# A change to a kernel

A Trainium2 kernel in raw Bass. Each change is traced through the code before it is run; then its result is given, and at the end why.

## The inputs

From the reference program:

~~~python
D_MODEL = 1024
BATCH = 1
SEQ = 256
DEPTH = 2
N_MIXERS = 2
N_POOL_LAYERS = (DEPTH + 1) // 2
N_ATTN_LAYERS = DEPTH // 2
POOL_WINDOWS = (2, 4, 8, 16)
POOL_GROUPS = len(POOL_WINDOWS)
POOL_CH = D_MODEL // POOL_GROUPS
ATTN_PATTERNS = ((128, 1), (512, 4), (2048, 16))
N_ATTN_GROUPS = len(ATTN_PATTERNS)
HEAD_DIM = 64
N_HEADS = D_MODEL // HEAD_DIM
Q_BLOCK = 128
N_EXPERTS = 64
TOP_K = 8
N_EXPERT_GROUPS = 8
TOPK_GROUPS = 4
D_EXPERT = 256
D_SHARED = 256
ROUTED_SCALE = 2.5
EXPERT_ROWS = 256
ALPHA = (2 * DEPTH) ** 0.25
BETA = (8 * DEPTH) ** -0.25
LN_EPS = 1e-5
kernel_name = "hybrid_pool_dilated_attn_moe_deepnorm"
F32 = jnp.float32
_drawn_inputs = setup_inputs
def setup_inputs(seed: int = 0) -> dict:
    key = jax.random.key(seed)
    ks = jax.random.split(key, 22)
    D = D_MODEL
    def nrm(k, shape, std):
        return jax.random.normal(k, shape, F32) * std
    return {
        "x": nrm(ks[0], (BATCH, SEQ, D), 1.0),
        "c": nrm(ks[1], (BATCH, D), 1.0),
        "ada_w": nrm(ks[2], (DEPTH, D, 6 * D), 0.2 * D ** -0.5),
        "ada_b": nrm(ks[3], (DEPTH, 6 * D), 0.02),
        "pool_w_in": nrm(ks[4], (N_POOL_LAYERS, D, D), D ** -0.5),
        "pool_w_grp": nrm(ks[5], (N_POOL_LAYERS, POOL_GROUPS, POOL_CH, POOL_CH), POOL_CH ** -0.5),
        "pool_scale": 1.0 + nrm(ks[6], (N_POOL_LAYERS, D), 0.1),
        "pool_w_out": nrm(ks[7], (N_POOL_LAYERS, D, D), BETA * D ** -0.5),
        "attn_w_in": nrm(ks[8], (N_ATTN_LAYERS, D, N_ATTN_GROUPS * 3 * D), D ** -0.5),
        "attn_w_out": nrm(ks[9], (N_ATTN_LAYERS, D, D), BETA * D ** -0.5),
        "ln1_g": 1.0 + nrm(ks[10], (DEPTH, D), 0.05),
        "ln1_b": nrm(ks[11], (DEPTH, D), 0.02),
        "router_w": nrm(ks[12], (DEPTH, D, N_EXPERTS), D ** -0.5),
        "router_b": nrm(ks[13], (DEPTH, N_EXPERTS), 0.01),
        "exp_w_gu": nrm(ks[14], (DEPTH, N_EXPERTS, D, 2 * D_EXPERT), D ** -0.5),
        "exp_w_down": nrm(ks[15], (DEPTH, N_EXPERTS, D_EXPERT, D), BETA * D_EXPERT ** -0.5),
        "sh_w_gu": nrm(ks[16], (DEPTH, D, 2 * D_SHARED), D ** -0.5),
        "sh_w_down": nrm(ks[17], (DEPTH, D_SHARED, D), BETA * D_SHARED ** -0.5),
        "ln2_g": 1.0 + nrm(ks[18], (DEPTH, D), 0.05),
        "ln2_b": nrm(ks[19], (DEPTH, D), 0.02),
    }
def setup_inputs(seed=0):
    import zlib
    import numpy as np
    out = dict(_drawn_inputs(seed))
    spreads = {}
    factors = {}
    for name, (base, spread) in spreads.items():
        noise = np.random.default_rng([zlib.crc32(name.encode()), seed]).standard_normal(out[name].shape)
        drawn = base * np.exp(spread * noise) if base else spread * noise
        out[name] = __import__('jax').numpy.asarray(drawn.astype(out[name].dtype))
    for name, factor in factors.items():
        out[name] = (out[name] * factor).astype(out[name].dtype)
    return out
~~~

## The kernel

This version passes the check below. Parts that the changes do not touch are left out, as marked.

~~~python
import math
from contextlib import ExitStack
import numpy as np
import concourse.bass as bass
from concourse import mybir
F32 = mybir.dt.float32
F32R = mybir.dt.float32r
BF16 = mybir.dt.bfloat16
I32 = mybir.dt.int32
ALU = mybir.AluOpType
ACT = mybir.ActivationFunctionType
AX = mybir.AxisListType
P = 128
D = 1024
KD = D // P
T = 256
TT = T // P
LAYERS = 2
MODS = 6
SH1, SC1, G2, G1, SH2, SC2 = range(MODS)
SOURCE = {SH1: 0, SC1: 1, G1: 2, SH2: 3, SC2: 4, G2: 5}
# ... lines 22 to 25 left out
HD = 64
# ... lines 27 to 45 left out
HALF = 512
UNIT = 2048
UNITS = 12
OUTSIDE = 1e30
C_ID, C_TRI, C_SLOT, C_LOW = 0, 128, 256, 320
C_SEL, C_ONE = 384, 385
C_WORDS = 386
# ... lines 53 to 59 stand in the diff
    c = np.zeros((P, C_WORDS), np.float32)
    c[:, C_ID:C_ID + P] = np.eye(P)
# ... lines 62 to 89 left out
        self.engine, self.sem, self.n = engine, sem, 0
# ... lines 91 to 94 left out
    def settle(self):
        self.engine.wait_ge(self.sem, self.n)
def build(nc, a, out):
    ctx = ExitStack()
    with ctx:
        def sb(name, shape, dt=F32):
            return ctx.enter_context(nc.sbuf_tensor(name, shape, dt))
        def sem(name):
            return ctx.enter_context(nc.semaphore(name))
# ... lines 104 to 109 left out
        hT = sb("h_transposed", [P, KD, T])
        lnp = sb("norm_gain_bias", [P, 2, D])
        cst = sb("constants", [P, C_WORDS])
        cbf = sb("constants_bf16", [P, 2 * P], BF16)
        ident2 = sb("identity_twice", [P, E])
        acc = sb("modulation_sums", [P, 2, HALF])
        cols = sb("columns", [P, COL_WORDS])
        scale = sb("h_scale", [P, 4, KD])
        shiftc = sb("h_shift", [P, 4, KD])
        unused = sb("unused", [P, 1])
        modc = sb("scale_plus_one", [P, 4])
        rb = sb("router_bias", [P, E])
        csil = sb("condition_silu", [P, KD])
        crep = sb("condition_repeated", [P, KD, 32])
# ... lines 124 to 149 left out
        PS = ctx.enter_context(nc.psum_tensor("psum", [P, 8, HALF], F32))
        ident = cst[:, C_ID:C_ID + P]
        trib, onesb = (cbf[:, n * P:(n + 1) * P] for n in range(2))
        BGU, BD, BG = 4, 5, 7
        def phase(name, byte, shape, dt=F32):
            return nc.alloc_sbuf_tensor_at(name, shape, dt, offset=arena + 4 * UNITS * UNIT + byte)
        def in_route(name, n, shape, dt=F32):
# ... lines 157 to 164 left out
        def in_weights(name, unit, shape, dt=F32, byte=0):
# ... lines 166 to 173 left out
        hfs = phase("h_parts", 16384, [P, 2, TT, KD, P], F32R)
# ... lines 175 to 184 left out
        more_sums = phase("more_modulation_sums", 8192, [P, 2, HALF])
# ... lines 186 to 195 left out
        distT = in_weights("distances", 11, [P, TT, HALF])
        pT = in_weights("probabilities_T", 11, [P, TT, HALF], byte=4096)
        def units(u0, n):
# ... lines 199 to 205 stand in the diff
            at = ada_place[n]
            if at == "S":
                return slots0
            if at == "X":
                return ada_late
            return units(at, 2).rearrange("p (k n) -> p k n", k=KD)
        def loaded(n):
            return ada_in[ada_place[n]], 16 * ada_place[:n + 1].count(ada_place[n])
        def sum_bank(n):
            return 3 if n >= 17 else 2 if n == 16 else (6, 7, 4, 5)[n - 12] if n >= 12 else 6 + n % 2
# ... lines 216 to 229 stand in the diff
            return units(3 * s + 2, 1).rearrange("p (k n) -> p k n", k=KH)
# ... lines 231 to 237 left out
        def proj_banks(n):
            return slice(4 + 2 * (n % 2), 6 + 2 * (n % 2))
        def is_query(n):
# ... lines 241 to 255 stand in the diff
        y_ready = sem("mixer_or_experts_ready")
        y_read = sem("y_read")
        var_ready, dev_ready, stat_ready, norm_ready = sem("var_ready"), sem("dev_ready"), sem("stat_ready"), sem("norm_ready")
        x_ready = [sem(f"x_ready{t}") for t in range(TT)]
        lnp_in, rw_in, rb_in = sem("lnp_in"), sem("rw_in"), sem("rb_in")
        hi_ready, lo_ready = sem("hi_ready"), sem("lo_ready")
# ... lines 262 to 264 left out
        sh_gu, sh_silu, sh_h, sh_T, sh_HT, sh_dn = (sem(n) for n in ("sh_gu", "sh_silu", "sh_h", "sh_T", "sh_HT", "sh_dn"))
# ... lines 266 to 317 left out
            return 17 + h // 2 if h % 2 == 0 and 2 <= h <= 10 else ADA_SLICES - 1 if h == HEADS - 2 else None
# ... lines 319 to 331 stand in the diff
            return (4, 5, 1, 3)[g]
        def tokens_in(v, ks, t):
            return v[:, ks].rearrange("p k (r i) -> p k r i", r=4)[:, :, :, t * 32:(t + 1) * 32]
# ... lines 335 to 343 left out
        def gain(engine, ops, step, n, tiles=range(TT)):
# ... lines 345 to 350 left out
            for t in tiles:
# ... lines 352 to 354 left out
                ops.tensor_tensor(x[:, t], x[:, t], lnp[:, 1], ALU.add).then_inc(x_ready[t], 1)
            for t in tiles:
                engine.wait_ge(x_ready[t], n + 1)
        def slice_lower(ops, n):
            ops.tensor_tensor(wr[n % 3][:, 1], slice_w(n), wr[n % 3][:, 0].bitcast(F32), ALU.subtract).then_inc(w_lo, 1)
        @block.sync
        def _(sp):
            def load_ada(n):
# ... lines 363 to 395 stand in the diff
            def experts(L):
# ... lines 397 to 399 left out
                def load_gu(e, s):
# ... lines 401 to 414 stand in the diff
                load_gu(3, 3)
# ... lines 416 to 482 left out
        def _(pool):
            step = Steps(pool, pool_steps)
            G = nc.gpsimd
            def load_norm(n):
                L, s = n // 2, n % 2
                for i, name in enumerate((f"ln{s + 1}_g", f"ln{s + 1}_b")):
                    pool.dma_start(lnp[:, i, :], a[name][L][None, :].broadcast_to([P, D])).then_inc(lnp_in, 16)
# ... lines 490 to 492 left out
                pool.dma_start(rb[:, :], a["router_b"][L][None, :].broadcast_to([P, E])).then_inc(rb_in, 16)
# ... lines 494 to 510 stand in the diff
                    G.tensor_tensor(hsh[:, t], hsh[:, t], sgs[:, t], ALU.mult).then_inc(sh_h, 1)
# ... lines 512 to 523 stand in the diff
            gain(pool, G, step, 0)
# ... lines 525 to 543 left out
        def _(act):
            copy = nc.scalar.copy
            act.wait_ge(cols_in, 16)
            nc.scalar.activation(csil[:, :], cols[:, COL_COND:COL_COND + KD], ACT.Silu).then_inc(cond_ready, 1)
            def ada_copy(n):
                act.wait_ge(ada_mm, ON_PE.index(n) + 1)
                if sums_free(n):
                    act.wait_ge(sum_mm, sums_free(n))
                copy(sums(n), PS[:, sum_bank(n), :]).then_inc(ada_copied, 1)
            def modulated(m, t, half, mms):
                act.wait_ge(hT_mm, mms)
                for k in range(4 * half, 4 * half + 4):
# ... lines 556 to 569 stand in the diff
                    copy(u[:, t, half * HALF:(half + 1) * HALF], PS[:, u_bank(half, t), :]).then_inc(u_act, 1)
            for g in range(4):
                act.wait_ge(z_mm, g + 1)
                copy(zT[:, 2 * g:2 * g + 2, :], PS[:, z_bank(g), :].rearrange("p (k t) -> p k t", k=2)).then_inc(z_act, 1)
            for k in range(KD):
                act.wait_ge(y1_mm, k // 2 + 1)
                nc.scalar.activation(y1T[:, k, :], PS[:, y1_bank(k // 2), (k % 2) * T:(k % 2 + 1) * T], ACT.Copy,
                                     scale=cols[:, COL_POOL + k:COL_POOL + k + 1]).then_inc(y1_act, 1)
            def load_sqrt():
                nc.scalar.activation(unused[:, :], cst[:, C_ONE:C_ONE + 1], ACT.Sqrt)
            def norm(n, tiles=range(TT)):
                for t in tiles:
                    deviation_root(n, t)
                    normalised(n, t)
# ... lines 584 to 586 left out
            def normalised(n, t):
                act.wait_ge(stat_ready, TT * n + t + 1)
                nc.scalar.activation(x[:, t, :], tmp[:, t, :], ACT.Identity, bias=shift[:, t:t + 1],
                                     scale=rstd[:, t:t + 1]).then_inc(norm_ready, 1)
            def moe(L):
                lo = loops[L]
                m = 2 * L + 1
                def slots_act(b, k, bank):
                    return nc.scalar.activation(XgT[b][:, k, :], PS[:, bank, :], ACT.Identity,
                                                bias=shiftc[:, m, k:k + 1], scale=scale[:, m, k:k + 1])
                def high(t):
                    copy(hfs[:, 0, t], x[:, t].rearrange("p (q k) -> p k q", k=KD)).then_inc(hi_ready, 1)
                def shared_parts(t):
                    act.wait_ge(sh_gu, TT * L + t + 1)
# ... lines 601 to 607 stand in the diff
                    nc.scalar.activation(score[:, :, :], PS[:, BGU, T:T + TT * E].rearrange("p (t e) -> p t e", t=TT), ACT.Sigmoid).then_inc(sig_ready, 1)
# ... lines 609 to 627 stand in the diff
                    act.wait_ge(sum_read, 24)
                    modulated(m, 0, 0, 4 * m + 1)
                    normalised(2, 1)
                    act.wait_ge(norm_ready, TT * 2 + 2)
# ... lines 632 to 636 left out
                    nc.scalar.activation(unused[:, :], cst[:, C_ONE:C_ONE + 1], ACT.Silu)
                    shared_T(0)
# ... lines 639 to 647 stand in the diff
                nw = act.value_load(waves[0:1, 0:1], min_val=1, max_val=T // SLOTS)
                with act.Fori(0, nw) as w:
                    with act.Fori(0, NO // 2) as g:
                        for i in range(8):
                            n = (w * (NO // 2) + g) * 8 + i
                            act.wait_ge(lo.gu_mm, n + 1)
                            nc.scalar.activation(sg[:, :], PS[:, BGU, 0:HID], ACT.Silu).then_inc(lo.silu, 1)
# ... lines 655 to 659 left out
                            for half in range(2):
                                act.wait_ge(lo.dn_mm, n * 2 + (half + 1))
                                nc.scalar.activation(yw[:, 0, half * HALF:(half + 1) * HALF], PS[:, BD + half, :], ACT.Copy,
                                                     scale=wslot[:, 0:1]).then_inc(lo.yh, 1)
# ... lines 664 to 738 left out
        def _(dve):
# ... lines 740 to 748 left out
            def gemv(n, part=None):
                if part in (None, 0):
                    dve.wait_ge(*loaded(n))
                    dve.wait_ge(sum_mm, sums_free(n))
                for k in range(KD) if part is None else range(4 * part, 4 * part + 4):
                    if k == 0:
                        last = V.tensor_scalar(sums(n), ada_w(n)[:, 0, :], csil[:, 0:1], None, ALU.mult)
                    else:
                        last = V.scalar_tensor_tensor(sums(n), ada_w(n)[:, k, :], csil[:, k:k + 1], sums(n),
                                                      ALU.mult, ALU.add)
                    if k == KD - 1:
                        last.then_inc(ada_acc, 1)
                    else:
                        step(last)
                        step.settle()
            def ada_final(n):
                dve.wait_ge(sum_mm, n + 1)
                L, kind = ada_slice[n]
                half = ada_half(n)
                if kind in (G1, G2):
# ... lines 769 to 771 left out
                    V.scalar_tensor_tensor(g, PS[:, sum_bank(n), :], 1.0, g, ALU.add, ALU.add).then_inc(sum_read, 1)
                    return
                m = stage_of(n)
                ks = slice(4 * half, 4 * half + 4)
                at = COL_BIAS + (2 * m + (kind in (SH1, SH2))) * KD + 4 * half
# ... lines 777 to 788 stand in the diff
                    V.tensor_tensor(shiftc[:, m, ks], modc[:, :], cols[:, at + KD:at + KD + 4], ALU.mult).then_inc(sum_read, 1)
                else:
                    dve.wait_ge(sum_read, n)
                    step(V.tensor_tensor(shiftc[:, m, ks], shiftc[:, m, ks], bias, ALU.add))
                    step.settle()
                    V.tensor_tensor(shiftc[:, m, ks], total, shiftc[:, m, ks], ALU.add).then_inc(sum_read, 1)
            def modulated(m, t, half, mms):
                dve.wait_ge(hT_mm, mms)
                for k in range(4 * half, 4 * half + 4):
# ... lines 798 to 816 stand in the diff
                count = 2 * TT * n + 2 * t + b + 1
                dve.wait_ge(y_ready, count)
                V.tensor_tensor(y, y, gate[:, n % 2, c], ALU.mult).then_inc(y_read, 1)
# ... lines 820 to 828 left out
            def deviation(n, t):
                dve.wait_ge(dev_ready, TT * n + t + 1)
                step(V.reciprocal(rstd[:, t:t + 1], rstd[:, t:t + 1]))
                step.settle()
                V.scalar_tensor_tensor(shift[:, t:t + 1], mv[:, t, 0:1], -1.0, rstd[:, t:t + 1], ALU.mult, ALU.mult).then_inc(stat_ready, 1)
            def norm(n):
# ... lines 835 to 841 left out
                if n == 0:
# ... lines 843 to 858 stand in the diff
                V.tensor_tensor(sel[:, :, :], score[:, :, :], bc_t(rb[:, :]), ALU.add).then_inc(sel_used, 1)
# ... lines 860 to 894 left out
                step.settle()
# ... lines 896 to 904 stand in the diff
                step.settle()
# ... lines 906 to 940 left out
            def moe(L):
# ... lines 942 to 945 left out
                def lower_h(t):
                    dve.wait_ge(hi_ready, TT * L + t + 1)
# ... lines 948 to 958 stand in the diff
                slot_matrix(lo, 0, 0)
                dve.wait_ge(sh_gu, TT * (L + 1))
                slot_matrix(lo, 1, OCT)
                V.memset(negmax[:, :], 0.0).then_inc(lo.h, 1)
# ... lines 963 to 968 stand in the diff
                        for i in range(8):
                            n = (w * (NO // 2) + g) * 8 + i
                            dve.wait_ge(lo.silu, n + 1)
                            V.tensor_tensor(hx[:, :], sg[:, :], PS[:, BGU, HID:2 * HID], ALU.mult).then_inc(lo.h, 1)
# ... lines 973 to 1096 left out
        def _(pe):
            mm = nc.tensor.matmul
            def ada(n):
                pe.wait_ge(*loaded(n))
                if bank_read(n):
                    pe.wait_ge(sum_read, bank_read(n))
                for k in range(KD):
                    cg = 32 * (k % 4)
                    last = mm(PS[cg:cg + 32, sum_bank(n), :], crep[:, k, :], ada_w(n)[:, k, :], start=k < 4, stop=k >= 4, tile_position=(0, cg))
                last.then_inc(ada_mm, 1)
            def ada_sum(n):
                on_pe = n in ON_PE
                if on_pe:
                    pe.wait_ge(ada_copied, ON_PE.index(n) + 1)
                else:
                    pe.wait_ge(ada_acc, ON_DVE.index(n) + 1)
                if bank_read(n):
                    pe.wait_ge(sum_read, bank_read(n))
                one = cst[:, C_SEL:C_SEL + 1] if on_pe else cst[:, C_ONE:C_ONE + 1]
                if ada_slice[n][1] in (G1, G2):
                    mm(PS[:, sum_bank(n), :], one.broadcast_to([P, P]), sums(n), start=True, stop=True).then_inc(sum_mm, 1)
                    return
                for k in range(4):
                    last = mm(PS[:, sum_bank(n), k:k + 1], sums(n)[:, k * P:(k + 1) * P], one, start=True, stop=True)
                last.then_inc(sum_mm, 1)
            def transpose_h(m, t):
                if m:
                    pe.wait_ge(norm_ready, TT * (m - 1) + t + 1)
                for k in range(KD):
                    chunk = hT_chunk(m, t, k)
                    if m == 2:
                        chunk = chunk.rearrange("p (r i) -> p i r", r=4)
# ... lines 1129 to 1165 stand in the diff
                    pe.wait_ge(u_act, g + 2)
# ... lines 1167 to 1180 left out
            for t in range(TT):
                for half in range(2):
                    for k in range(KD):
                        if t == 0 and half == 0:
                            pe.wait_ge(y1_act, max(k + 1, 2))
                            pe.wait_ge(wout_in[k // 4], 16)
# ... lines 1187 to 1192 stand in the diff
                lo = loops[L]
                m = 2 * L + 1
                def router():
                    pe.wait_ge(hT_act, (4, 17)[L])
                    pe.wait_ge(hT_dve, (4, 13)[L])
                    pe.wait_ge(rw_in, 16 * (L + 1))
                    for k in range(KD):
                        r = slice(k % 2 * E, (k % 2 + 1) * E)
                        last = mm(PS[r, BGU, 0:T], rw[:, k, :], hT[:, k, :], start=k < 2, stop=k >= KD - 2, tile_position=(0, k % 2 * E))
                    last.then_inc(logits_T_mm, 1)
                    pe.wait_ge(logits_T, L + 1)
                    for t in range(TT):
                        last = mm(PS[:, BGU, T + t * E:T + (t + 1) * E], lgT[:, t * P:(t + 1) * P], ident2[:, :], start=True, stop=True)
                    last.then_inc(logits_mm, 1)
                def shared_up(t, ks=range(KD)):
                    pe.wait_ge(shw_in, 32 * (L + 1))
                    for k in ks:
                        last = mm(PS[:, shared_bank(L, t), :], hT[:, k, t * P:(t + 1) * P], gu_w(3)[:, k, :], start=k == 0, stop=k == KD - 1)
                    if k == KD - 1:
                        last.then_inc(sh_gu, 1)
                def ranks():
                    pe.wait_ge(mask_ready, L + 1)
                    mm(PS[:, BGU, 0:E], trib, maskb[:, 0], start=True, stop=True)
                    mm(PS[:, BGU, E:2 * E], onesb, maskb[:, 0], start=True, stop=False)
                    mm(PS[:, BGU, E:2 * E], trib, maskb[:, 1], start=False, stop=True)
                    mm(PS[:, BGU, 2 * E:3 * E], onesb, maskb[:, 0], start=True, stop=False)
                    mm(PS[:, BGU, 2 * E:3 * E], onesb, maskb[:, 1], start=False, stop=True).then_inc(rank_mm, 1)
                def shared_transposes(t):
                    pe.wait_ge(sh_h, TT * L + t + 1)
                    for k in range(KH):
                        last = nc.tensor.transpose(PS[:, 2, k * T + t * P:k * T + (t + 1) * P], hsh[:, t, k::KH], ident)
# ... lines 1224 to 1260 stand in the diff
                            last = mm(PS[:, bank, :], hfs[:, s, t, k, :], Pm[b][:, t, :],
                                      start=s == 0 and t == 0, stop=s == 1 and t == TT - 1)
                    last.then_inc(lo.fill, 1)
                def scatter(done=None):
                    for t in range(TT):
                        for half in range(2):
# ... lines 1267 to 1269 left out
                            if done is not None:
# ... lines 1271 to 1289 stand in the diff
                    with pe.Fori(0, NO // 2) as g:
# ... lines 1291 to 1458 left out
def packed(v):
# ... lines 1460 to 1463 left out
    def k_p(w, width):
        n = w.shape[1] // width
        return w.reshape(KD, P, n, width).transpose(2, 1, 0, 3).reshape(n, P, KD * width)
    columns = np.arange(D).reshape(P, KD).T.reshape(-1)
# ... lines 1468 to 1473 stand in the diff
    cols[:, COL_COND:COL_COND + KD] = by_column(v["c"][0])
    cols[:, COL_POOL:COL_POOL + KD] = v["pool_scale"][0].reshape(KD, P).T
# ... lines 1476 to 1479 left out
    for n, (g, b, L) in enumerate((("ln1_g", "ln1_b", 0), ("ln2_g", "ln2_b", 0), ("ln1_g", "ln1_b", 1))):
# ... lines 1481 to 1507 left out
~~~

## The check

Each version is built for the chip and then run in the instruction-level simulator with its race detector on. The run must end, and the outputs must be finite and agree with the reference within bounds. A version can fail by a data race, a semaphore race, a deadlock, NaN or inf, wrong values, a read of memory that it has not written, or a refusal by the build. The simulator fills memory that was never written with NaN and refuses most reads of bytes that still belong to an earlier tile. The race detector takes semaphore waits and drains, with what follows from them, as order. Queue order serves between TensorE's matmuls and transposes, except in the row-tile case below; on another engine it does not order a compute instruction's write after an earlier compute instruction's read, whatever the distance. It also counts as data races, when nothing orders them, two engines on one PSUM bank and 32-partition quadrant, reads included; two matmuls from different row tiles of one tiling mode into one bank and quadrant; and two Pool instructions in which different Q7 cores both read or both write the same 16 partitions, the cores being counted from each operand's start partition. A wait on an engine's compute instruction covers its earlier compute instructions. Most reads of SBUF or PSUM bytes last written under another tensor's name are refused, padding included.

## Change 1, to the kernel above

~~~diff
--- before.py
+++ after.py
@@ -53,7 +53,9 @@
 COL_COND, COL_POOL, COL_BIAS, COL_NORM = 0, 8, 16, 80
 COL_WORDS = 128
 ADA_SLICES = 2 * MODS * LAYERS
-ON_PE = (0, 1, 2, 3, 10, 11, 12, 13, 14, 15)
+ON_PE = (10, 11, 12, 13, 14, 15)
+QUARTERS = 4
+QCOL = D // QUARTERS
 ON_DVE = (4, 5, 6, 7, 8, 9, 16, 17, 18, 19, 20, 21, 22, 23)
 def constant_arrays():
     i = np.arange(P)
@@ -199,7 +201,7 @@
             return W[:, u0 * UNIT:(u0 + n) * UNIT]
         ada_slice = [(0, s) for s in (SC1, SH1)] * 2 + [(0, G1)] * 2 + [(0, s) for s in (SC2, SH2)] * 2 + [(0, G2)] * 2
         ada_slice += [(1, s) for s in (SC1, SH1)] * 2 + [(1, G1)] * 2 + [(1, s) for s in (SC2, SH2)] * 2 + [(1, G2)] * 2
-        ada_place = [0, 2, 4, 6, "S", 0, 2, 4, 6, "S", "X", "S", 0, 2, 4, 6] + ["S"] * 8
+        ada_place = [None] * 4 + ["S", 4, 6, 8, 10, "S", "X", "S", 0, 2, 4, 6] + ["S"] * 8
         def ada_half(n):
             return n % 2 if ada_slice[n][1] in (G1, G2) else n % 4 // 2
         def ada_w(n):
@@ -216,14 +218,18 @@
         def bank_read(n):
             return n if n >= 16 else 0 if n < 2 else min(n - 1, 12)
         def sums(n):
-            return acc[:, n % 2, :] if n >= 16 or n % 4 < 2 else more_sums[:, n % 4 - 2, :]
+            return acc[:, n % 2, :] if n >= 16 or n % 4 < 2 or n in (10, 11) else more_sums[:, n % 4 - 2, :]
         def sums_free(n):
-            return max(16, n - 1) if n >= 16 else max(0, n - 3)
+            return max(16, n - 1) if n >= 16 else n - 1 if n in (10, 11) else max(4, n - 3)
         def stage_of(n):
             L, kind = ada_slice[n]
             return 2 * L + (kind in (SC2, SH2))
-        w_in = [units(8 + 2 * i, 2).rearrange("p (k n) -> p k n", k=KD // 2) for i in range(2)]
-        w_out = units(8, 4).rearrange("p (k n) -> p k n", k=KD)
+        def quarter_w(i, q):
+            return units((0, 1, 4, 5)[q] + 2 * i, 1).rearrange("p (k n) -> p k n", k=KD)
+        def quarter_sums(i, q):
+            return acc[:, i, q % 2 * QCOL:(q % 2 + 1) * QCOL]
+        w_in = units(8, 4).rearrange("p (k n) -> p k n", k=KD)
+        w_out = units(0, 4).rearrange("p (k n) -> p k n", k=KD)
         def gu_w(s):
             return units(3 * s, 2).rearrange("p (k n) -> p k n", k=KD)
         def dn_w(s):
@@ -241,15 +247,18 @@
             return n < 9 * BATCHES and n % 9 % 3 == 0
         x_in, cols_in, const_in = sem("x_in"), sem("cols_in"), sem("const_in")
         ident_ready, cond_ready = sem("ident_ready"), sem("cond_ready")
-        ada_in = {u0: sem(f"ada_in{u0}") for u0 in (0, 2, 4, 6, "S", "X")}
+        ada_in = {u0: sem(f"ada_in{u0}") for u0 in (0, 2, 4, 6, 8, 10, "S", "X")}
         ada_mm, ada_copied, ada_acc = sem("ada_mm"), sem("ada_copied"), sem("ada_accumulated")
         sum_mm, sum_read, gate_in = sem("ada_sum_mm"), sem("ada_sum_read"), [sem(f"gate_bias_in{i}") for i in range(2)]
         dve_steps, pool_steps = sem("dve_steps"), sem("pool_steps")
         h_ready, h_act = sem("h_chunk_ready"), sem("h_chunk_ready_act")
         hT_mm = sem("hT_mm")
         hT_act, hT_dve = sem("hT_act"), sem("hT_dve")
-        win_in = [sem(f"win_in{half}") for half in range(2)]
-        wout_in, wgrp_in, first_u = [sem(f"wout_in{i}") for i in range(2)], sem("wgrp_in"), sem("first_u_mm")
+        win_in = [sem(f"win_in{q}") for q in range(QUARTERS)]
+        quarter_in = [[sem(f"{name}_in{q}") for q in range(QUARTERS)] for name in ("scale_w", "shift_w")]
+        scale_mm, shift_mm, quarter_copied, shift_acc = sem("scale_mm"), sem("shift_mm"), sem("quarter_copied"), sem("shift_acc")
+        hq_act, hq_dve = sem("hq_act"), sem("hq_dve")
+        wout_in, wgrp_in = [sem(f"wout_in{i}") for i in range(2)], sem("wgrp_in")
         u_mm, u_act, u_dve = sem("u_mm"), sem("u_act"), sem("u_dve")
         z_mm, z_act, z_dve = sem("z_mm"), sem("z_act"), sem("z_dve")
         y1_mm, y1_act, y1_dve = sem("y1_mm"), sem("y1_act"), sem("y1_dve")
@@ -319,13 +328,13 @@
         def mixer_bank(n, t):
             return ((4, 0), (0, 2), (6, 4), (0, 2))[n][t]
         def hT_bank(m, t):
-            return ((0, 2), (2, 4), (0, 2), (2, 0))[m][t]
+            return (None, (2, 4), (0, 2), (2, 0))[m][t]
         def shared_bank(L, t):
-            return (0, 2)[L] + t
+            return 2 + t
         def hT_chunk(m, t, k):
             return PS[:, hT_bank(m, t) + k // 4, k % 4 * P:(k % 4 + 1) * P]
         def u_bank(half, t):
-            return ((0, 2), (4, 5))[half][t]
+            return 2 + 2 * half + t
         def z_bank(g):
             return (1, 3, 0, 2)[g]
         def y1_bank(g):
@@ -363,33 +372,27 @@
                 L, s = ada_slice[n]
                 sp.dma_start(ada_w(n)[:, :, :] if ada_place[n] in ("S", "X") else ada_w(n), a["ada_w"][L, SOURCE[s], ada_half(n)]).then_inc(loaded(n)[0], 16)
             sp.dma_start(cols[:, :], a["cols"]).then_inc(cols_in, 16)
-            load_ada(0)
             sp.dma_start(x[:, :, :], a["x"][0].rearrange("(t p) d -> p t d", p=P)).then_inc(x_in, 16)
             sp.dma_start(cst[:, :], a["consts"]).then_inc(const_in, 16)
-            load_ada(1)
-            sp.dma_start(units(8, 2), a["pool_w_in"][0]).then_inc(win_in[0], 16)
-            load_ada(2)
-            load_ada(3)
-            sp.dma_start(units(10, 2), a["pool_w_in"][1]).then_inc(win_in[1], 16)
+            for q in range(QUARTERS):
+                rows = slice(q % 2 * UNIT, (q % 2 + 1) * UNIT)
+                for i, kind in enumerate((SC1, SH1)):
+                    sp.dma_start(quarter_w(i, q), a["ada_w"][0, SOURCE[kind], q // 2][:, rows].rearrange("p (k n) -> p k n", k=KD)).then_inc(quarter_in[i][q], 16)
+                sp.dma_start(units(8 + q, 1), a["pool_w_in"][q // 2][:, rows]).then_inc(win_in[q], 16)
             sp.dma_start(bands[:, :, :, :], a["bands"].rearrange("p (t g n) -> p t g n", t=TT, g=4)).then_inc(wgrp_in, 16)
             sp.dma_start(w_grp[:, :, :, :], a["pool_w_grp"].rearrange("p (g a f) -> p g a f", g=4, a=2)).then_inc(wgrp_in, 16)
             load_ada(4)
-            sp.wait_ge(ada_mm, 1)
+            sp.wait_ge(scale_mm, 4)
             load_ada(5)
-            sp.wait_ge(ada_mm, 2)
+            sp.wait_ge(shift_acc, 2)
             load_ada(6)
-            sp.wait_ge(first_u, 1)
-            sp.dma_start(units(8, 2), a["pool_w_out"][0]).then_inc(wout_in[0], 16)
-            sp.wait_ge(ada_mm, 3)
+            for i in range(2):
+                sp.dma_start(units(2 * i, 2), a["pool_w_out"][i]).then_inc(wout_in[i], 16)
+            sp.wait_ge(u_mm, 4)
             load_ada(7)
-            sp.wait_ge(u_mm, 4)
-            sp.dma_start(units(10, 2), a["pool_w_out"][1]).then_inc(wout_in[1], 16)
-            sp.wait_ge(ada_mm, 4)
             load_ada(8)
             sp.wait_ge(ada_acc, 1)
             load_ada(9)
-            sp.wait_ge(y1_mm, KD // 2)
-            load_ada(10)
             def shared(L):
                 sp.dma_start(gu_w(3), a["sh_w_gu"][L].rearrange("(p k) n -> p k n", k=KD)).then_inc(shw_in, 16)
                 sp.dma_start(dn_w(3), a["sh_w_down"][L].rearrange("(p k) n -> p k n", k=KH)).then_inc(shw_in, 16)
@@ -401,14 +404,17 @@
                     sp.dma_start(gu_w(s), gu_all[:, e]).then_inc(lo.gu_in[s], 16)
                 def load_dn(e, s):
                     sp.dma_start(dn_w(s), dn_all[:, e]).then_inc(lo.dn_in[s], 16)
-                for e in range(3):
-                    if L == 0:
-                        sp.wait_ge(ada_acc, (3, 4, 5)[e])
-                        if e == 2:
-                            sp.wait_ge(ada_acc, 6)
-                            load_ada(11)
-                            sp.wait_ge(y_ready, 2 * TT)
-                            shared(0)
+                if L == 0:
+                    sp.wait_ge(ada_acc, 5)
+                    shared(0)
+                    sp.wait_ge(y1_mm, KD // 2)
+                    load_ada(10)
+                    load_gu(2, 2)
+                    load_dn(2, 2)
+                    sp.wait_ge(ada_acc, 6)
+                    load_ada(11)
+                    sp.wait_ge(y_ready, 2 * TT)
+                for e in range(3 if L else 2):
                     load_gu(e, e)
                     load_dn(e, e)
                 sp.wait_ge(sh_gu, TT * (L + 1))
@@ -494,17 +500,12 @@
             def load_gate(L, i):
                 row = (2, 5)[i]
                 pool.dma_start(gate[:, i, :], a["ada_b"][L][None, row * D:(row + 1) * D].broadcast_to([P, D])).then_inc(gate_in[i], 16)
-            pool.wait_ge(ada_mm, 3)
+            pool.wait_ge(scale_mm, 4)
             for i in range(2):
                 load_gate(0, i)
             load_norm(0)
             load_router_bias(0)
             load_router(0)
-            def lower_h():
-                pool.wait_ge(y_ready, 2 * TT)
-                for t in range(TT):
-                    pool.wait_ge(hi_ready, t + 1)
-                    G.tensor_tensor(hfs[:, 1, t], x[:, t].rearrange("p (q k) -> p k q", k=KD), hfs[:, 0, t].bitcast(F32), ALU.subtract).then_inc(lo_ready, 1)
             def shared_hidden(L):
                 for t in range(TT):
                     pool.wait_ge(sh_silu, TT * L + t + 1)
@@ -512,12 +513,12 @@
             def first_values(L):
                 lo = loops[L]
                 if L == 0:
-                    pool.wait_ge(ada_mm, 5)
+                    pool.wait_ge(ada_mm, 1)
+                    pool.wait_ge(norm_ready, TT)
                 else:
                     pool.wait_ge(norm_ready, TT * 2 + TT)
                 G.memset(yw[:, :, :].bitcast(F32), 0.0).then_inc(lo.yl, 1)
                 G.memset(PT[:, :].bitcast(F32), 0.0).then_inc(lo.PT, 1)
-            lower_h()
             first_values(0)
             shared_hidden(0)
             pool.wait_ge(loops[0].h, 3)
@@ -556,14 +557,20 @@
                     last = nc.scalar.activation(hT[:, k, t * P:(t + 1) * P], hT_chunk(m, t, k), ACT.Identity,
                                                 bias=shiftc[:, m, k:k + 1], scale=scale[:, m, k:k + 1])
                 last.then_inc(hT_act, 1)
-            ada_copy(0)
-            ada_copy(1)
-            for half in range(2):
-                act.wait_ge(sum_read, 2 * half + 2)
-                modulated(0, 0, half, 4)
-                if half == 0:
-                    ada_copy(2)
-                    ada_copy(3)
+            for q in range(QUARTERS):
+                act.wait_ge(scale_mm, q + 1)
+                if q >= 2:
+                    act.wait_ge(sum_mm, q - 1)
+                copy(quarter_sums(0, q), PS[:, 6, 0:QCOL]).then_inc(quarter_copied, 1)
+                if q < 2:
+                    act.wait_ge(shift_mm, q + 1)
+                    copy(quarter_sums(1, q), PS[:, 6, QCOL:2 * QCOL]).then_inc(quarter_copied, 1)
+                act.wait_ge(sum_read, q + 1)
+                act.wait_ge(hT_mm, q + 1)
+                for k in (2 * q, 2 * q + 1):
+                    last = nc.scalar.activation(hT[:, k, 0:P], PS[:, 0, k % 2 * P:(k % 2 + 1) * P], ACT.Identity,
+                                                bias=shiftc[:, 0, k:k + 1], scale=scale[:, 0, k:k + 1])
+                last.then_inc((hq_act, hT_act)[q % 2], 1)
             for half in range(2):
                 for t in range(TT):
                     act.wait_ge(u_mm, 2 * half + t + 1)
@@ -601,7 +608,7 @@
                     copy(hsh[:, t], PS[:, shared_bank(L, t), HID:2 * HID])
                     nc.scalar.activation(sgs[:, t], PS[:, shared_bank(L, t), 0:HID], ACT.Silu).then_inc(sh_silu, 1)
                 def shared_T(t):
-                    act.wait_ge(sh_T, TT if L == 0 else TT + t + 1)
+                    act.wait_ge(sh_T, TT * L + t + 1)
                     copy(HTs[:, :, t * P:(t + 1) * P], PS[:, 2, :].rearrange("p (k t) -> p k t", k=KH)[:, :, t * P:(t + 1) * P]).then_inc(sh_HT, 1)
                 def sigmoid():
                     act.wait_ge(logits_mm, L + 1)
@@ -609,19 +616,21 @@
                 load_sqrt()
                 if L == 0:
                     norm(0, (0,))
-                    act.wait_ge(norm_ready, 1)
+                    act.wait_ge(sum_read, 8)
+                    modulated(m, 0, 0, 4 * m + 1)
+                    norm(0, (1,))
+                    act.wait_ge(norm_ready, 2)
                     high(0)
-                    norm(0, (1,))
-                    act.wait_ge(sum_read, 10)
-                    for t in range(TT):
-                        modulated(m, t, 0, 4 * m + 2 * t + 1)
+                    modulated(m, 1, 0, 4 * m + 3)
                     ada_copy(10)
+                    high(1)
+                    shared_parts(0)
+                    sigmoid()
+                    nc.scalar.activation(unused[:, :], cst[:, C_ONE:C_ONE + 1], ACT.Silu)
+                    shared_T(0)
+                    shared_parts(1)
+                    shared_T(1)
                     ada_copy(11)
-                    act.wait_ge(norm_ready, 2)
-                    high(1)
-                    sigmoid()
-                    for t in range(TT):
-                        shared_parts(t)
                 else:
                     norm(2, (0,))
                     deviation_root(2, 1)
@@ -639,9 +648,6 @@
                     shared_parts(1)
                     shared_T(1)
                 for k in (1, 3, 5, 7):
-                    if k == 7 and L == 0:
-                        for t in range(TT):
-                            shared_T(t)
                     act.wait_ge(lo.fill, k + 1)
                     slots_act(0, k, FIRST[k % 4]).then_inc(lo.copy_act, 1)
                 act.wait_ge(waves_ready, L + 1)
@@ -777,12 +783,7 @@
                 bias = cols[:, at:at + 4]
                 total = PS[:, sum_bank(n), 0:4]
                 at = COL_NORM + 2 * (m - 1) * KD + 4 * half
-                if m == 0:
-                    if kind == SC1:
-                        V.scalar_tensor_tensor(scale[:, 0, ks], total, 1.0, bias, ALU.add, ALU.add).then_inc(sum_read, 1)
-                    else:
-                        V.tensor_tensor(shiftc[:, 0, ks], total, bias, ALU.add).then_inc(sum_read, 1)
-                elif kind in (SC1, SC2):
+                if kind in (SC1, SC2):
                     step(V.scalar_tensor_tensor(modc[:, :], total, 1.0, bias, ALU.add, ALU.add))
                     step.settle()
                     step(V.tensor_tensor(scale[:, m, ks], modc[:, :], cols[:, at:at + 4], ALU.mult))
@@ -798,19 +799,38 @@
                     last = V.tensor_scalar(hT[:, k, t * P:(t + 1) * P], hT_chunk(m, t, k), scale[:, m, k:k + 1], shiftc[:, m, k:k + 1],
                                            ALU.mult, ALU.add)
                 last.then_inc(hT_dve, 1)
-            for half in range(2):
-                for n in (2 * half, 2 * half + 1):
-                    ada_final(n)
-                dve.wait_ge(sum_read, 2 * half + 2)
-                modulated(0, 1, half, 4)
-            gemv(4)
-            gemv(5)
-            gemv(6)
+            for q in range(QUARTERS):
+                if q >= 2:
+                    dve.wait_ge(quarter_in[1][q], 16)
+                    dve.wait_ge(sum_mm, q - 1)
+                    for k in range(KD):
+                        w = quarter_w(1, q)[:, k, :]
+                        if k == 0:
+                            last = V.tensor_scalar(quarter_sums(1, q), w, csil[:, 0:1], None, ALU.mult)
+                        else:
+                            last = V.scalar_tensor_tensor(quarter_sums(1, q), w, csil[:, k:k + 1], quarter_sums(1, q), ALU.mult, ALU.add)
+                        if k == KD - 1:
+                            last.then_inc(shift_acc, 1)
+                        else:
+                            step(last)
+                            step.settle()
+                ks = slice(2 * q, 2 * q + 2)
+                dve.wait_ge(sum_mm, q + 1)
+                step(V.scalar_tensor_tensor(scale[:, 0, ks], PS[:, 7, 0:2], 1.0, cols[:, COL_BIAS + 2 * q:COL_BIAS + 2 * q + 2], ALU.add, ALU.add))
+                step.settle()
+                V.tensor_tensor(shiftc[:, 0, ks], PS[:, 7, 2:4], cols[:, COL_BIAS + KD + 2 * q:COL_BIAS + KD + 2 * q + 2], ALU.add).then_inc(sum_read, 1)
+                dve.wait_ge(sum_read, q + 1)
+                dve.wait_ge(hT_mm, q + 1)
+                for k in (2 * q, 2 * q + 1):
+                    last = V.tensor_scalar(hT[:, k, P:2 * P], PS[:, 1, k % 2 * P:(k % 2 + 1) * P], scale[:, 0, k:k + 1], shiftc[:, 0, k:k + 1],
+                                           ALU.mult, ALU.add)
+                last.then_inc((hq_dve, hT_dve)[q % 2], 1)
+            for n in (4, 5, 6):
+                gemv(n)
             ada_final(4)
+            ada_final(5)
             gemv(7)
             gemv(8)
-            ada_final(5)
-            gemv(9)
             def residual(n, t, b):
                 y = PS[:, mixer_bank(n, t) + b, :]
                 c = slice(b * HALF, (b + 1) * HALF)
@@ -843,16 +863,17 @@
                     deviation(n, 0)
                     ada_final(6)
                     ada_final(7)
+                    gemv(9)
                     residual(n, 1, 0)
                 else:
                     residual(n, 1, 0)
                     deviation(n, 0)
                 residual(n, 1, 1)
                 variance(n, 1)
+                deviation(n, 1)
                 if n == 0:
                     ada_final(8)
                     ada_final(9)
-                deviation(n, 1)
             def route(L):
                 dve.wait_ge(rb_in, 16 * (L + 1))
                 dve.wait_ge(sig_ready, L + 1)
@@ -896,9 +917,6 @@
                 step(V.tensor_tensor(mask[:, :, :], rep[:, :, :], selm[:, :, :], ALU.not_equal))
                 step.settle()
                 copy(maskb[:, :, :], mask[:, :, :]).then_inc(mask_ready, 1)
-                if L == 0:
-                    ada_final(10)
-                    ada_final(11)
                 step(V.tensor_tensor(sel[:, :, :], score[:, :, :], mask[:, :, :], ALU.mult))
                 step.settle()
                 step(V.tensor_reduce(wsum[:, :], sel[:, :, :], AX.X, ALU.add))
@@ -948,11 +966,9 @@
                     V.tensor_tensor(hfs[:, 1, t], x[:, t].rearrange("p (q k) -> p k q", k=KD), hfs[:, 0, t].bitcast(F32), ALU.subtract).then_inc(lo_ready, 1)
                 dve.wait_ge(sum_read, (10, 24)[L])
                 modulated(m, 0, 1, 4 * m + 2)
-                if L == 1:
-                    lower_h(0)
+                lower_h(0)
                 modulated(m, 1, 1, 4 * m + 4)
-                if L == 1:
-                    lower_h(1)
+                lower_h(1)
                 dve.wait_ge(logits_T_mm, L + 1)
                 copy(lgT[:, :], PS[:, BGU, 0:T]).then_inc(logits_T, 1)
                 route(L)
@@ -963,6 +979,9 @@
                 for k in (0, 2, 4, 6):
                     dve.wait_ge(lo.fill, k + 1)
                     slots_dve(0, k, FIRST[k % 4]).then_inc(lo.copy_dve, 1)
+                if L == 0:
+                    ada_final(10)
+                    ada_final(11)
                 nw = dve.value_load(waves[0:1, 0:1], min_val=1, max_val=T // SLOTS)
                 with dve.Fori(0, nw) as w:
                     with dve.Fori(0, NO // 2) as g:
@@ -1129,37 +1148,57 @@
                     last = nc.tensor.transpose(chunk, x[:, t, k::KD], ident)
                     if k % 4 == 3:
                         last.then_inc(hT_mm, 1)
-            pe.wait_ge(ident_ready, 1)
-            ada(0)
+            def transpose_quarter(q):
+                for t in range(TT):
+                    for k in (2 * q, 2 * q + 1):
+                        last = nc.tensor.transpose(PS[:, t, k % 2 * P:(k % 2 + 1) * P], x[:, t, k::KD], ident)
+                last.then_inc(hT_mm, 1)
+            def quarter_ada(i, q):
+                pe.wait_ge(quarter_in[i][q], 16)
+                if q or i:
+                    pe.wait_ge(quarter_copied, 2 * q + i if q < 2 else q + 2)
+                for k in range(KD):
+                    cg = 32 * (k % 4)
+                    last = mm(PS[cg:cg + 32, 6, i * QCOL:(i + 1) * QCOL], crep[:, k, :], quarter_w(i, q)[:, k, :],
+                              start=k < 4, stop=k >= 4, tile_position=(0, cg))
+                last.then_inc((scale_mm, shift_mm)[i], 1)
+            def quarter_sum(q):
+                pe.wait_ge(quarter_copied, 2 * q + 2 if q < 2 else q + 3)
+                if q >= 2:
+                    pe.wait_ge(shift_acc, q - 1)
+                if q:
+                    pe.wait_ge(sum_read, q)
+                for i in range(2):
+                    one = cst[:, C_SEL:C_SEL + 1] if i == 0 or q < 2 else cst[:, C_ONE:C_ONE + 1]
+                    for k in range(2):
+                        last = mm(PS[:, 7, 2 * i + k:2 * i + k + 1], quarter_sums(i, q)[:, k * P:(k + 1) * P], one, start=True, stop=True)
+                last.then_inc(sum_mm, 1)
+            pe.wait_ge(const_in, 16)
+            pe.wait_ge(x_in, 16)
+            transpose_quarter(0)
             pe.wait_ge(ident_ready, 2)
-            pe.wait_ge(x_in, 16)
-            for t in range(TT):
-                transpose_h(0, t)
-            ada_sum(0)
-            ada(1)
-            ada_sum(1)
-            def pool_u(half, t, part):
-                for k in range(4 * part, 4 * part + 4):
-                    last = mm(PS[:, u_bank(half, t), :], hT[:, k, t * P:(t + 1) * P], w_in[part][:, k - 4 * part, half * HALF:(half + 1) * HALF],
+            quarter_ada(0, 0)
+            quarter_ada(1, 0)
+            quarter_sum(0)
+            for q in range(QUARTERS):
+                pe.wait_ge(win_in[q], 16)
+                pe.wait_ge((hq_act, hT_act)[q % 2], q // 2 + 1)
+                pe.wait_ge((hq_dve, hT_dve)[q % 2], q // 2 + 1)
+                for n in range(8):
+                    half, t, k = n // 4, n // 2 % 2, 2 * q + n % 2
+                    last = mm(PS[:, u_bank(half, t), :], hT[:, k, t * P:(t + 1) * P], w_in[:, k, half * HALF:(half + 1) * HALF],
                               start=k == 0, stop=k == KD - 1)
-                return last
-            pe.wait_ge(win_in[0], 16)
-            pe.wait_ge(hT_act, 1)
-            pe.wait_ge(hT_dve, 1)
-            pool_u(0, 0, 0)
-            pool_u(0, 1, 0)
-            ada(2)
-            pool_u(1, 0, 0)
-            ada_sum(2)
-            ada(3)
-            pool_u(1, 1, 0).then_inc(first_u, 1)
-            ada_sum(3)
-            pe.wait_ge(win_in[1], 16)
-            pe.wait_ge(hT_act, 2)
-            pe.wait_ge(hT_dve, 2)
-            for half in range(2):
-                for t in range(TT):
-                    pool_u(half, t, 1).then_inc(u_mm, 1)
+                    if k == KD - 1:
+                        last.then_inc(u_mm, 1)
+                    if q < QUARTERS - 1:
+                        if n == 1:
+                            quarter_ada(0, q + 1)
+                        if n == 3:
+                            transpose_quarter(q + 1)
+                            if q == 0:
+                                quarter_ada(1, q + 1)
+                        if n == 5:
+                            quarter_sum(q + 1)
             pe.wait_ge(wgrp_in, 32)
             for g in range(4):
                 if g % 2 == 0:
@@ -1187,6 +1226,8 @@
                         last = mm(PS[:, mixer_bank(0, t) + half, :], y1T[:, k, t * P:(t + 1) * P], w_out[:, k, half * HALF:(half + 1) * HALF],
                                   start=k == 0, stop=k == KD - 1)
                     last.then_inc(y_ready, 1)
+                    if t == 1 and half == 0:
+                        transpose_h(1, 0)
                 for n in (6 + 2 * t, 7 + 2 * t):
                     ada_sum(n)
             def moe(L):
@@ -1224,37 +1265,38 @@
                     last.then_inc(sh_T, 1)
                 def shared_down(t, half):
                     if half == 0:
-                        pe.wait_ge(sh_HT, TT * L + (TT if L == 0 else t + 1))
+                        pe.wait_ge(sh_HT, TT * L + t + 1)
                     for k in range(KH):
                         last = mm(PS[:, 2 * t + half, :], HTs[:, k, t * P:(t + 1) * P], dn_w(3)[:, k, half * HALF:(half + 1) * HALF],
                                   start=k == 0, stop=k == KH - 1, skip_group_check=True)
                     if t == TT - 1 and half == 1:
                         last.then_inc(sh_dn, 1)
-                transpose_h(m, 0)
                 if L == 0:
+                    pe.wait_ge(hT_act, 3)
+                    shared_up(0, range(KD // 2))
+                    transpose_h(m, 1)
                     ada(10)
-                    transpose_h(m, 1)
-                    ada(11)
-                    router()
-                    ada_sum(10)
-                    ada_sum(11)
-                    shared_up(0)
-                    ranks()
-                    shared_up(1)
+                    pe.wait_ge(hT_dve, 3)
+                    shared_up(0, range(KD // 2, KD))
                 else:
+                    transpose_h(m, 0)
                     pe.wait_ge(hT_act, 16)
                     pe.wait_ge(hT_dve, 12)
                     shared_up(0, range(KD // 2))
                     transpose_h(m, 1)
                     shared_up(0, range(KD // 2, KD))
-                    router()
-                    shared_transposes(0)
-                    shared_up(1)
-                    ranks()
-                    for half in range(2):
-                        shared_down(0, half)
-                    shared_transposes(1)
-                    shared_down(1, 0)
+                router()
+                shared_transposes(0)
+                shared_up(1)
+                ranks()
+                for half in range(2):
+                    shared_down(0, half)
+                shared_transposes(1)
+                if L == 0:
+                    ada(11)
+                    ada_sum(10)
+                    ada_sum(11)
+                shared_down(1, 0)
                 def gather(b, k, bank):
                     for s in range(2):
                         for t in range(TT):
@@ -1271,19 +1313,12 @@
                                 last.then_inc(done, 1)
                 pe.wait_ge(lo.P, 1)
                 pe.wait_ge(lo_ready, TT * (L + 1))
-                pe.wait_ge(sum_read, (12, 24)[L])
+                pe.wait_ge(sum_read, (10, 24)[L])
                 for k in range(KD):
                     if k >= 4:
                         pe.wait_ge((lo.copy_dve, lo.copy_act)[k % 2], (k - 2) // 2)
                     gather(0, k, FIRST[k % 4])
-                if L == 0:
-                    for t in range(TT):
-                        shared_transposes(t)
-                    for t in range(TT):
-                        for half in range(2):
-                            shared_down(t, half)
-                else:
-                    shared_down(1, 1)
+                shared_down(1, 1)
                 pe.wait_ge(waves_ready, L + 1)
                 nw = pe.value_load(waves[0:1, 0:1], min_val=1, max_val=T // SLOTS)
                 with pe.Fori(0, nw) as w:
@@ -1468,6 +1503,8 @@
     as_is = np.arange(D)
     order = np.concatenate([s * D + (as_is if s in (2, 5) else columns) for s in range(MODS)])
     v["ada_w"] = np.stack([p_k(w[:, order], HALF).reshape(MODS, 2, P, KD * HALF) for w in v["ada_w"]])
+    first = v["ada_w"][0, :2]
+    v["ada_w"][0, :2] = first.reshape(2, 2, P, KD, 2, QCOL).transpose(0, 1, 2, 4, 3, 5).reshape(first.shape)
     def by_column(w):
         return w.reshape(P, KD)
     cols = np.zeros((P, COL_WORDS), np.float32)
~~~

### Trace

1. Hunks in order.
   - `ON_PE` loses 0..3; `QUARTERS`, `QCOL` are new.
   - `ada_place`, `sums`, `sums_free` change; `quarter_w`, `quarter_sums` are new; `w_in` is units 8..11, `w_out` units 0..3.
   - Semaphores: `quarter_in`, `scale_mm`, `shift_mm`, `quarter_copied`, `shift_acc`, `hq_act`, `hq_dve`; `first_u` goes.
   - Banks: `hT_bank`, `shared_bank`, `u_bank`.
   - SP: quartered loads and reordered weights. Pool: `lower_h` removed, waits changed.
   - ACT: quarter loop; L=0 MoE opening reordered, with `sum_read` 8 in place of 10.
   - DVE: quarter loop, gemv order, `ada_final(8..11)` moved, `lower_h` for both layers.
   - PE: quarter helpers, interleaved `pool_u`, early `transpose_h(1, 0)`, new L=0 order. Host: `ada_w[0, :2]` repacked.

2. Do the quarter weights match? `quarter_w(0, q)` is units 0,1,4,5 and `quarter_w(1, q)` is 2,3,6,7, each 2048 words = 8 x 256. The host transposes (kind, half, P, KD, 2, 256) to (…, 2, KD, 256), so `rows` selects one contiguous [KD, 256] block. `SOURCE` of SC1 and SH1 is 1 and 0, both inside `[:2]`. `w_in` quarter q holds k = 2q, 2q+1, as the matmuls use. The data agree.

3. Bank 6. `quarter_copied` runs 1,2 (q=0), 3,4 (q=1), 5, 6. `quarter_ada(1,0)` waits 1, `(0,1)` waits 2, `(1,1)` waits 3, `(0,2)` waits 4, `(0,3)` waits 5. Each value covers the previous ACT read. `quarter_sum` waits 2,4,5,6, then `shift_acc` 1 and 2 for q=2,3, then `sum_read` q for bank 7. The reused `acc` halves wait `sum_mm >= q - 1`. Each reuse is ordered.

4. Banks 0 and 1. `transpose_quarter(q+1)` follows the waits on quarter q: `hq_*` 1, `hT_*` 1, `hq_*` 2, `hT_*` 2. After the loop `hT_mm` is 4, `hT_act` 2, `hT_dve` 2, `sum_mm` 4 and `sum_read` 4, the same totals as before. The first transpose reads `cst` and `x`, covered by `const_in` and `x_in`.

5. Units reused. `load_ada(5)` takes units 4,5 after `scale_mm` 4. `load_ada(6)` takes 6,7 after `shift_acc` 2. `w_out` takes 0..3 after `scale_mm` 4; the skill's TensorE page says matmuls complete in program order, so `quarter_ada(1,1)` is also finished. `load_ada(7)` and `(8)` take 8..11 after `u_mm` 4. `shared(0)` takes 9..11 after `ada_acc` 5. Expert 2 takes 6..8 after that. Experts 0 and 1 wait `y_ready` 4, which frees `w_out`. These close.

6. Do modulation sums collide? `sums(10)` and `sums(11)` now use `acc`; they wait `sum_mm` 9 and 10, after sums 8 and 9. `sums_free(12)` is 9, yet `ada_copy(12)` also waits `ada_mm` 3, and `ada(12)` follows `ada_sum(10)` on PE. That closes by the PE order. Left-out SP lines may hold further `ada_mm` counts; they cannot be judged.

7. Can early `transpose_h(1, 0)` deadlock? PE stands at t=1 after half 0, waiting `norm_ready` 1. That needs tile 0's residuals (`y_ready` 2), variance and `deviation(0, 0)`, all placed before `residual(n, 1, 0)`. `ada_sum(6)` and `(7)` were issued after t=0. Its banks 2,3 were read by ACT before `y1_act` 8. There is no cycle in the printed lines.

8. Does ACT's new wait `sum_read >= 8` cover what `modulated(1, 0, 0, 5)` reads? The call reads `scale[:, 1, k]` and `shiftc[:, 1, k]` for k = 0..3. `ada_slice` puts (SC2, SH2) of layer 0 at n = 6,7,8,9. The half is `n % 4 // 2`: n=6 gives 2 // 2 = 1, n=7 gives 3 // 2 = 1, n=8 gives 0, n=9 gives 0. In `ada_final`, `ks = slice(4 * half, 4 * half + 4)`. Finals 6 and 7 therefore write columns 4..7; columns 0..3 come from finals 8 and 9, the ninth and tenth increments. The old wait of 10 covered both pairs; 8 covers only the wrong one.

9. Could another wait hold ACT back? `hT_mm` 5 comes from `transpose_h(1, 0)`, issued before the last mixer matmul group. `norm_ready` 1 depends on tile 0 only. `ada_sum(8)` is issued after t=1, half 1, so nothing before the modulation implies final 8.

10. Which way does the order fall? DVE now runs `deviation(n, 1)` and only then `ada_final(8)`. `deviation(0, 1)` waits `dev_ready` 2, whose signal belongs to ACT's `norm(0, (1,))`, issued after `modulated(m, 0, 0, …)`. A wait on that later ACT instruction covers the earlier reads. So the DVE write is ordered after the ACT read on every schedule. This is not an unordered pair; the read always comes first.

11. What does it read? The writers of `scale[:, 1, 0:4]` and `shiftc[:, 1, 0:4]` are `ada_final(8)` and `(9)`; the quarter loop writes only stage index 0. The printed lines have no earlier writer. The simulator's fill is NaN there, so `hT[:, 0:4, 0:128]` becomes NaN. `shared_up(0, range(KD // 2))` and the router matmul consume it, giving NaN hidden values and logits.

12. Remaining places. DVE `modulated(m, 0, 1, …)` keeps `sum_read` 10. Shared banks 2,3 are written after PE waits `hT_act` 3, with bank 3 needed only for tile 1 after the later `hT_dve` waits in `router`. Pool's `gain` follows `lo.h` 3, after DVE's `lower_h`. `ada(11)` reads its slots before the gather's `lo.fill`. None precedes the fault.

13. The certain fault is step 8: `sum_read` 8 releases ACT before the half-0 scale and shift exist, and step 10 fixes the order so that no race report should come first. The forecast is NaN entering through the never-written scale and shift columns; a report naming the unwritten read itself is the near alternative.

Verdict before the run: it produces NaN or inf (chance of passing: 4 in 100).

### Result

The version read memory that it had not written, or went out of bounds.

~~~text
RuntimeError: Attempt to read data for sbuf tensor h_shift (id: 19) accessed memory that's uninitialized
~~~

## Trying a fix

Step 8 found it: `h_shift` is `shiftc`, the bias of `modulated(1, 0, 0, 5)`. A repair must let increments 7 and 8 bring half 0. Raising 8 to 10 would deadlock by step 10. Separately, finals 10 and 11 must precede the gathers that likely reuse their banks.

~~~diff
--- before.py
+++ after.py
@@ -204,5 +204,5 @@
         ada_place = [None] * 4 + ["S", 4, 6, 8, 10, "S", "X", "S", 0, 2, 4, 6] + ["S"] * 8
         def ada_half(n):
-            return n % 2 if ada_slice[n][1] in (G1, G2) else n % 4 // 2
+            return n % 2 if ada_slice[n][1] in (G1, G2) else n % 6 // 2
         def ada_w(n):
             at = ada_place[n]
@@ -977,10 +977,10 @@
                 slot_matrix(lo, 1, OCT)
                 V.memset(negmax[:, :], 0.0).then_inc(lo.h, 1)
+                if L == 0:
+                    ada_final(10)
+                    ada_final(11)
                 for k in (0, 2, 4, 6):
                     dve.wait_ge(lo.fill, k + 1)
                     slots_dve(0, k, FIRST[k % 4]).then_inc(lo.copy_dve, 1)
-                if L == 0:
-                    ada_final(10)
-                    ada_final(11)
                 nw = dve.value_load(waves[0:1, 0:1], min_val=1, max_val=T // SLOTS)
                 with dve.Fori(0, nw) as w:
@@ -1314,5 +1314,5 @@
                 pe.wait_ge(lo.P, 1)
                 pe.wait_ge(lo_ready, TT * (L + 1))
-                pe.wait_ge(sum_read, (10, 24)[L])
+                pe.wait_ge(sum_read, (12, 24)[L])
                 for k in range(KD):
                     if k >= 4:
~~~

With `n % 6 // 2`, slices 6 and 7 carry half 0 in both load and final, so `sum_read` 8 covers ACT's columns 0..3; DVE keeps 10 for half 1. Finals 10 and 11 need only PE work issued before the gathers, so waiting for 12 closes no cycle. The remaining risk is a left-out overlap, such as `ada_late`, or a second race that the early stop hid. A pass is more likely than not. Chance of passing: 66 in 100.

The patched version passed the check.

The run confirms that the read of unwritten memory is gone; no chip run was made of the patched version. The remap cures it, and also swaps slices 18..21, which load and final follow alike. Moving finals 10 and 11 rests on a guess at the left-out `FIRST`, was not tested alone, and gives up their overlap with the gathers. "need only PE work" is false: `ada_sum` also waits for ACT's `ada_copied`. "A repair must" is too strict: calling `norm(0, (1,))` before the wait and raising the wait to 10 would also have half 0 written before the read, but it gives up the early modulation (not run).

## Why change 1 failed

Deciding rule: the check refuses most reads of unwritten memory and, as its message shows, this one; the code fixes which columns are unwritten. The count of `sum_read` says how many increments have come, the first four from the quarter loop and the rest from finals, and `ada_half` says which columns the scale and shift finals wrote.

Before the change ACT waited for `sum_read` 10, and DVE issued finals 8 and 9 ahead of `deviation(n, 1)`, so both halves were written whatever their order.

A chip would be harmed: nothing in this kernel has written those shift columns by then, so leftover bytes would enter `hT` (not run).

The trace in hindsight. The trace found the cause, but its forecast outcome was not exact: NaN was predicted, while the run stopped on the unwritten read that step 13 kept as the near alternative. Step 8 decided it.

Step 11 is false in "becomes NaN": the simulator refused the read of `h_shift`, so `hT` was never filled from it. Step 13 repeats this in "NaN entering".

Step 10 rested on left-out lines for the `dev_ready` increment. The first result shows that no race or deadlock was reported before this read, and the pass shows none in the patched version. Neither settles whether the late `ada_final(10)` and `ada_final(11)` were safe against the gathers, since `FIRST` is left out and the patched version moved them.

To carry over. When a counting wait is changed, or the producers that it counts are reordered, map each increment up to the count to the bytes its producer writes, and compare them with the bytes the consumer reads.
